# A change to a kernel

A Trainium2 kernel in Tile. Each change is traced through the code before it is run; then its result is given, and at the end why.

## The inputs

From the reference program:

~~~python
D_MODEL = 2048
BATCH = 1
SEQ = 256
DEPTH = 2
N_A = DEPTH // 2
N_B = DEPTH - N_A
EPS = 1e-6
D_FF = 4 * D_MODEL
GLA_HEADS = 4
GLA_DK = (D_MODEL // 2) // GLA_HEADS
GLA_DV = D_MODEL // GLA_HEADS
GLA_GATE_RANK = 16
GLA_GATE_TAU = 16.0
GLA_CHUNK = 64
GLA_QK = GLA_HEADS * GLA_DK
GLA_VV = GLA_HEADS * GLA_DV
GLA_IN = 2 * GLA_QK + 2 * GLA_VV + GLA_GATE_RANK
SWA_HEAD_DIM = 64
SWA_Q_HEADS = D_MODEL // SWA_HEAD_DIM
SWA_KV_HEADS = SWA_Q_HEADS // 8
SWA_GROUP = SWA_Q_HEADS // SWA_KV_HEADS
SWA_WINDOW = 128
SWA_BLOCK = 128
kernel_name = "yoco_gla_swa_sink_hybrid"
_drawn_inputs = setup_inputs
def setup_inputs(seed: int = 0) -> dict:
    key = jax.random.key(seed)
    ks = jax.random.split(key, 20)
    n = jax.random.normal
    f = jnp.float32
    D = D_MODEL
    kvw = SWA_KV_HEADS * SWA_HEAD_DIM
    return {
        "x": n(ks[0], (BATCH, SEQ, D), f),
        "norm_mix": 1.0 + 0.02 * n(ks[1], (DEPTH, D), f),
        "norm_mlp": 1.0 + 0.02 * n(ks[2], (DEPTH, D), f),
        "mlp_w1": n(ks[3], (DEPTH, D, D_FF), f) * D ** -0.5,
        "mlp_w2": n(ks[4], (DEPTH, D_FF, D), f) * D_FF ** -0.5,
        "a_w_in": n(ks[5], (N_A, D, GLA_IN), f) * D ** -0.5,
        "a_w_g2": n(ks[6], (N_A, GLA_GATE_RANK, GLA_QK), f) * GLA_GATE_RANK ** -0.5,
        "a_b_g": 0.1 * n(ks[7], (N_A, GLA_QK), f),
        "a_g_o": 1.0 + 0.02 * n(ks[8], (N_A, GLA_DV), f),
        "a_w_o": n(ks[9], (N_A, GLA_VV, D), f) * GLA_VV ** -0.5,
        "kv_norm": 1.0 + 0.02 * n(ks[10], (D,), f),
        "kv_w_k": n(ks[11], (D, kvw), f) * D ** -0.5,
        "kv_w_v": n(ks[12], (D, kvw), f) * D ** -0.5,
        "kv_g_k": 1.0 + 0.02 * n(ks[13], (SWA_HEAD_DIM,), f),
        "b_w_q": n(ks[14], (N_B, D, SWA_Q_HEADS * SWA_HEAD_DIM), f) * D ** -0.5,
        "b_g_q": 1.0 + 0.02 * n(ks[15], (N_B, SWA_HEAD_DIM), f),
        "b_sinks": 0.5 * n(ks[16], (N_B, SWA_Q_HEADS), f),
        "b_w_o": n(ks[17], (N_B, SWA_Q_HEADS * SWA_HEAD_DIM, D), f) * D ** -0.5,
    }
def setup_inputs(seed=0):
    import zlib
    import numpy as np
    out = dict(_drawn_inputs(seed))
    spreads = {}
    factors = {'a_g_o': 5.132, 'kv_norm': 8.0, 'kv_g_k': 8.0, 'b_g_q': 8.0, 'b_sinks': 34.54}
    for name, (base, spread) in spreads.items():
        noise = np.random.default_rng([zlib.crc32(name.encode()), seed]).standard_normal(out[name].shape)
        drawn = base * np.exp(spread * noise) if base else spread * noise
        out[name] = __import__('jax').numpy.asarray(drawn.astype(out[name].dtype))
    for name, factor in factors.items():
        out[name] = (out[name] * factor).astype(out[name].dtype)
    return out
~~~

## The kernel

This version passes the check below. Parts that the changes do not touch are left out, as marked.

~~~python
from contextlib import ExitStack
import concourse.bass as bass
import concourse.tile as tile
from concourse import mybir
from concourse.masks import make_identity
from concourse._compat import with_exitstack
F32 = mybir.dt.float32
F32R = mybir.dt.float32r
I32 = mybir.dt.int32
AF = mybir.ActivationFunctionType
ALU = mybir.AluOpType
AX = mybir.AxisListType
PSUM = bass.MemoryType.PSUM
P = 128
T = 256
NT = T // P
D = 2048
KT = D // P
C = 512
NC4 = D // C
EPS = 1e-6
H = 4
DK = 256
DV = 512
RANK = 16
TAU = 16.0
GLR0 = 6144
LEVELS = (64, 32, 16, 8, 4, 2, 1)
HD = 64
NEG = -1.0e30
WS = 3
WHL = 4
WPRI = 60
QPRI = 100
LV = 2
WARM = 11
CS = 13
RS = 4
MX = 2
SQ = (3, 2)
ATT = (5, 3), (10, 8), (11, 10)
ATT_LAST = (5, 3), (10, 8), (11, 10)
@with_exitstack
def yoco_kernel(ctx: ExitStack, tc: tile.TileContext, x, norms, mlp_w1, mlp_w2, a_w_in, w_glr, w_gate, a_g_o, a_w_o,
                kv_w_k, kv_w_v, kv_g_k, b_w_q, b_g_q, b_sinks, b_w_o, out):
    nc = tc.nc
    const = ctx.enter_context(tc.tile_pool(name="const", bufs=1))
    xp = ctx.enter_context(tc.tile_pool(name="xp", bufs=NC4))
    actp = ctx.enter_context(tc.tile_pool(name="actp", bufs=8))
    wp = ctx.enter_context(tc.tile_pool(name="wp", bufs=2))
    sm = ctx.enter_context(tc.tile_pool(name="sm", bufs=2))
    ps = {tag: ctx.enter_context(tc.tile_pool(name=f"ps_{tag}", bufs=n, space=PSUM))
          for tag, n in (("tp", 2), ("ms", 2), ("acc", 4))}
    def bank(shape, tag, dtype=F32):
        return ps[tag].tile(shape, dtype, name=tag, tag=tag)
    def small():
        return bank([P, C], "ms")
    due, now = {}, [0]
    def later(n, fn):
        due.setdefault(now[0] + n, []).append(fn)
    def tick():
        now[0] += 1
        for fn in due.pop(now[0], ()):
            fn()
    def mm(o, l, r, start=True, stop=True, **kw):
        nc.tensor.matmul(o, lhsT=l, rhs=r, start=start, stop=stop, **kw)
    ident = const.tile([P, P], F32, name="ident")
    make_identity(nc, ident)
    identr = const.tile([P, P], F32R, name="identr")
    nc.vector.tensor_copy(out=identr, in_=ident)
    ones = const.tile([P, P], F32, name="ones")
    nc.gpsimd.memset(ones, 1.0)
    gT = const.tile([P, 5 * KT], F32, name="gT")
    with tc.high_priority(offset=WPRI):
        nc.scalar.dma_start(out=gT, in_=norms)
    G_MIX0, G_MIX1, G_MLP0, G_MLP1, G_KV = (gT[:, KT * i:KT * (i + 1)] for i in range(5))
    idle = bank([P, P], "ms")
    for _ in range(WARM):
        mm(idle, ones, ones)
    warm = const.tile([P, 1], F32, name="warm")
    nc.scalar.copy(out=warm, in_=ones[:, 0:1])
    mhalf = const.tile([P, 8], F32, name="mhalf")
    nc.gpsimd.memset(mhalf, -0.5)
    def halve(ws, o=C, n=2, between=None):
        whs = [wp.tile([P, 2, C], F32R, name="wh", tag="wh", bufs=WHL) for _ in range(2)]
        wl = wp.tile([P, 4, C], F32R, name="wl", tag="wl", bufs=WS)
        with tc.high_priority(offset=WPRI):
            for k in range(0, 4, n):
                wh = whs[k // 2]
                js, ks = slice(k % 2, k % 2 + n), slice(k, k + n)
                with ExitStack() as order:
                    if between:
                        for ins in between(k):
                            order.enter_context(tc.issue_after(ins.ins))
                    h = nc.scalar.copy(out=wh[:, js, :o], in_=ws[:, ks, :o])
                    l = nc.vector.tensor_sub(out=wl[:, ks, :o], in0=ws[:, ks, :o], in1=wh.bitcast(F32)[:, js, :o])
                if between:
                    last[:] = h, l
        return [(whs[k // 2][:, k % 2], wl[:, k]) for k in range(4)]
    def split_w(parts, step=4, queue=nc.sync, between=None):
        ws = wp.tile([P, 4, C], F32, name="ws", tag="ws", bufs=WS)
        with tc.high_priority(offset=WPRI):
            for k in range(0, 4, step):
                ks = slice(k, k + step)
                o = 0
                for ap in parts:
                    n = ap.shape[1]
                    queue.dma_start(out=ws[:, ks, o:o + n],
                                    in_=ap[k * P:(k + step) * P].rearrange("(k p) n -> p k n", p=P))
                    o += n
        return halve(ws, o, min(step, 2), between)
    def piece(w, col, n=C):
        return lambda kq: [w[kq * C:(kq + 1) * C, col:col + n]]
    def gemm_mov(src, act, evac, step=4):
        accs = []
        def run(kq):
            if kq == 0:
                accs.extend(bank([P, C], "acc") for _ in range(NT))
            halves = split_w(src(kq), step)
            ah, al, _ = act[kq]
            for k in range(4):
                wh, wl = halves[k]
                for t in reversed(range(NT)):
                    tt = slice(t * P, (t + 1) * P)
                    st, sp = kq == 0 and k == 0, kq == 3 and k == 3
                    mm(accs[t], ah[:, k, tt], wh, st, False, skip_group_check=True)
                    mm(accs[t], ah[:, k, tt], wl, False, False, skip_group_check=True)
                    mm(accs[t], al[:, k, tt], wh, False, sp, skip_group_check=True)
                if k == 1:
                    tick()
            tick()
            if kq == 3:
                for t in reversed(range(NT)):
                    evac(t, accs[t])
        return run
    def gemm_sta(src, act, evac, widths=(P, P, P, P), step=4, first=(nc.sync,)):
        nf = len(widths)
        accs = []
        def run(kq):
            if kq == 0:
                accs.extend(bank([P, 2, T], "acc") for _ in range((nf + 1) // 2))
            halves = split_w(src(kq), step, *(() if kq else first))
            ah, al, _ = act[kq]
            for k in range(4):
                wh, wl = halves[k]
                for f in range(nf):
                    st, sp = kq == 0 and k == 0 and f % 2 == 0, kq == 3 and k == 3
                    o = accs[f // 2][:widths[f], f % 2, :]
                    fs = slice(f * P, f * P + widths[f])
                    mm(o, wh[:, fs], ah[:, k], st, False, skip_group_check=True)
                    mm(o, wl[:, fs], ah[:, k], False, False, skip_group_check=True)
                    mm(o, wh[:, fs], al[:, k], False, sp, skip_group_check=True)
                if k == 1:
                    tick()
            tick()
            if kq == 3:
                for b, acc in enumerate(accs):
                    evac(b, acc)
        return run
    wide_tags = [("acc",) * 4, ("tp", "ms", "tp", "ms")]
    def gemm_wide(src, act, evac, last=False):
        accs = []
        tags = wide_tags[0]
        wide_tags.reverse()
        def run(kq):
            if kq == 0:
                accs.extend(bank([P, 2, T], tag) for tag in tags)
            halves = split_w(src(kq))
            ah, _, a = act[kq]
            order = [(k, f) for k in range(4) for f in range(4)]
            if kq == 0:
                order = [(k, 2 * h + f) for h in range(2) for k in range(4) for f in range(2)]
            if last and kq == 3:
                order = [(k, f) for f in range(4) for k in range(4)]
            for i, (k, f) in enumerate(order):
                wh, wl = (w[:, f * P:(f + 1) * P] for w in halves[k])
                mm(accs[f].rearrange("p u t -> p (u t)"), wh, a[:, k].rearrange("p u t -> p (u t)"),
                   kq == 0 and k == 0, False, skip_group_check=True)
                mm(accs[f][:, 1], wl, ah[:, k], False, kq == 3 and k == 3, skip_group_check=True)
                if i == 7:
                    tick()
                if last and kq == 3 and k == 3:
                    evac(f, accs[f])
            tick()
            if kq == 3 and not last:
                for f in range(4):
                    evac(f, accs[f])
        return run
    def go_all(run):
        for kq in range(4):
            run(kq)
    def new_act():
        a = actp.tile([P, 4, 2, T], F32R, name="act", tag="act")
        return a[:, :, 0], a[:, :, 1], a
    def scaled(act, kt, src, gcol):
        ah, al, _ = act
        h = nc.scalar.activation(out=ah[:, kt], in_=src, func=AF.Copy, scale=gcol)
        l = nc.vector.scalar_tensor_tensor(out=al[:, kt], in0=src, scalar=gcol, in1=ah.bitcast(F32)[:, kt],
                                           op0=ALU.mult, op1=ALU.subtract)
        return h, l
    def rsqrt(o, v, src, mul, n):
        nc.vector.tensor_scalar(out=v, in0=src, scalar1=mul, scalar2=EPS, op0=ALU.mult, op1=ALU.add)
        nc.gpsimd.tensor_tensor(out=o, in0=v, in1=mhalf[:, :n], op=ALU.pow)
    def along(rb, r):
        pt = small()
        for t in range(NT):
            rw = sm.tile([P, P], F32, name="rw", tag="rw")
            nc.vector.tensor_scalar(out=rw, in0=ones, scalar1=r[:, t:t + 1], scalar2=None, op0=ALU.mult)
            mm(pt[:, t * P:(t + 1) * P], rw, ident)
        nc.scalar.copy(out=rb, in_=pt[:, :T])
    def twice(rb):
        return rb.rearrange("p (o n) -> p o n", o=1).broadcast_to([P, 2, T])
    xt = [xp.tile([P, 4, T], F32, name="xt", tag="xt") for c in range(NC4)]
    act0 = []
    def load_x(c):
        for k in range(0, 4, 2):
            r = c * C + k * P
            with tc.high_priority(offset=WPRI):
                nc.sync.dma_start(out=xt[c][:, k:k + 2], in_=x[r:r + 2 * P].rearrange("(k p) t -> p k t", p=P))
        act0.append(new_act())
        if c:
            for kt in range(4):
                scaled_x(c, kt)
    def scaled_x(c, kt):
        return scaled(act0[c], kt, xt[c][:, kt], G_MIX0[:, c * 4 + kt:c * 4 + kt + 1])
    def scaled_x0(k):
        if k % 2 == 0:
            with ExitStack() as order:
                for ins in last:
                    order.enter_context(tc.issue_after(ins.ins))
                scaled_x(0, k)
                last[:] = scaled_x(0, k + 1)
        return last
    last = []
    rstd = sm.tile([P, NT], F32, name="rstd", tag="rstd")
    rb = sm.tile([P, T], F32, name="rb", tag="rb")
    ga = ExitStack()
    gp = ga.enter_context(tc.tile_pool(name="gp", bufs=1))
    ss = gp.tile([P, 2, T], F32, name="ss")
    rbq = gp.tile([P, T], F32, name="rbq")
    rb4, rbq4 = (a.rearrange("p (o t n) -> p o t n", o=1, t=NT).broadcast_to([P, 2, NT, P]) for a in (rb, rbq))
    sqx = []
    def square_x(c):
        if c % 2 == 0:
            sqx.append(actp.tile([P, 2, 4, T], F32, name="sqx", tag="act"))
        nc.scalar.activation(out=sqx[c // 2][:, c % 2], in_=xt[c], func=AF.Square)
    def sum_x():
        a, b = sqx
        nc.vector.tensor_add(out=a, in0=a, in1=b)
        nc.vector.tensor_add(out=a[:, 0], in0=a[:, 0], in1=a[:, 1])
        nc.vector.tensor_add(out=ss, in0=a[:, 0, :2], in1=a[:, 0, 2:])
        nc.vector.tensor_add(out=ss[:, 0], in0=ss[:, 0], in1=ss[:, 1])
    def norm_x():
        pt = small()
        for t in range(NT):
            mm(pt[:, t:t + 1], ss[:, 0, t * P:(t + 1) * P], ones[:, 0:1])
        v = sm.tile([P, NT], F32, name="rv", tag="rv")
        rsqrt(rstd, v, pt[:, :NT], 1.0 / D, NT)
    def rstd_x():
        for c in range(NC4):
            later(2 + c // 2, lambda c=c: square_x(c))
        later(5, sum_x)
        later(7, norm_x)
        later(8, lambda: along(rb, rstd))
        later(8, lambda: nc.scalar.mul(out=rbq, in_=rb, mul=DK ** -0.5))
    g2 = ga.enter_context(tc.tile_pool(name="g2", bufs=2))
    cum = gp.tile([P, NT, P], F32, name="cum")
    nc.gpsimd.memset(cum, 1.0 / TAU)
    for t, sign in enumerate((1, -1)):
        nc.gpsimd.affine_select(out=cum[:, t], in_=cum[:, t], compare_op=ALU.is_ge, fill=0.0, base=0,
                                pattern=[[sign, P]], channel_multiplier=-sign)
    masks = {}
    for s in LEVELS:
        nb = P // (2 * s)
        m = gp.tile([P, NT, nb], F32, name=f"mask{s}")
        nc.gpsimd.memset(m, 1.0)
        for t in range(NT):
            nc.gpsimd.affine_select(out=m[:, t], in_=m[:, t], compare_op=ALU.is_ge, fill=0.0, base=-s * t,
                                    pattern=[[-2 * s, nb]], channel_multiplier=1)
            nc.gpsimd.affine_select(out=m[:, t], in_=m[:, t], compare_op=ALU.is_ge, fill=0.0, base=s * t + s - 1,
                                    pattern=[[2 * s, nb]], channel_multiplier=-1)
        masks[s] = m
    go = gp.tile([P, DV], F32, name="go")
    nc.gpsimd.dma_start(out=go, in_=a_g_o[0].rearrange("(o n) -> o n", o=1).broadcast_to([P, DV]))
    wgh = gp.tile([P, 1024], F32R, name="wgh")
    wgl = g2.tile([P, 1024], F32R, name="wgl", tag="mlev")
    zin = gp.tile([P, T], F32R, name="zin")
    def load_gate():
        wg = g2.tile([P, 1024], F32, name="wg", tag="mlev")
        nc.gpsimd.dma_start(out=wg, in_=w_gate)
        nc.scalar.copy(out=wgh, in_=wg)
        nc.vector.tensor_sub(out=wgl, in0=wg, in1=wgh.bitcast(F32))
    def glr(acc, n):
        ws = wp.tile([P, KT, P], F32, name="ws", tag="ws", bufs=WS)
        nc.sync.dma_start(out=ws, in_=w_glr.rearrange("(k p) n -> p k n", p=P))
        for j in range(2):
            js = slice(8 * j, 8 * j + 8)
            wh = wp.tile([P, 8, P], F32R, name="wh", tag="wh", bufs=WHL)
            nc.scalar.copy(out=wh, in_=ws[:, js])
            nc.vector.tensor_sub(out=wh[:, :, 64:96], in0=ws[:, js, 64:96], in1=wh.bitcast(F32)[:, :, 64:96])
            for k in range(8):
                kt = 8 * j + k
                mm(acc.rearrange("p u t -> p (u t)"), wh[:, k],
                   act0[kt // 4][2][:, kt % 4].rearrange("p u t -> p (u t)"), kt == 0, kt == KT - 1)
                if kt % 4 == 3:
                    tick()
        def evac():
            z = g2.tile([P, T], F32, name="z", tag="og")
            nc.scalar.copy(out=z, in_=acc[:, 1])
            nc.vector.tensor_add(out=z, in0=acc[:, 0], in1=z)
            nc.vector.tensor_mul(out=z, in0=z, in1=rb)
            nc.gpsimd.memset(z[96:128], 1.0)
            nc.scalar.copy(out=zin, in_=z)
            nc.vector.tensor_sub(out=zin[32:64], in0=z[32:64], in1=zin.bitcast(F32)[32:64])
        later(n, evac)
    la = actp.tile([P, NT, 1024], F32, name="la", tag="act")
    bT, qT, kTt = (actp.tile([P, 2, NT, 4, P], F32, name=n, tag="act") for n in ("bT", "qT", "kTt"))
    la, bT, qT, kTt = ([a[:, i] for i in range(2)] for a in (la, bT, qT, kTt))
    AT = gp.tile([P, 3, H, P], F32, name="AT")
    nc.gpsimd.memset(AT, 0.0)
    def gate(t, hh):
        cs = slice(hh * C, (hh + 1) * C)
        zp = bank([P, C], "ms")
        for i, w in enumerate((wgh, wgl)):
            mm(zp, zin[:, t * P:(t + 1) * P], w[:, cs], i == 0, i == 1)
        e = g2.tile([P, C], F32, name="e", tag="og")
        nc.scalar.activation(out=e, in_=zp, func=AF.Abs)
        nc.scalar.activation(out=e, in_=e, func=AF.Exp, scale=-1.0)
        nc.scalar.activation(out=e, in_=e, func=AF.Ln, bias=1.0)
        nc.vector.scalar_tensor_tensor(out=la[t][:, cs], in0=zp, scalar=0.0, in1=e, op0=ALU.min, op1=ALU.subtract)
    def two(a, b):
        return a[:, :, 2 * b:2 * b + 2].rearrange("p t c n -> p c t n")
    def cumsum(c2):
        bp = bank([P, 2, NT, P], "ms")
        for j in range(2):
            for t in range(NT):
                mm(bp[:, j, t, :], la[t][:, (2 * c2 + j) * P:(2 * c2 + j + 1) * P], cum[:, t])
        nc.scalar.copy(out=two(bT[c2 // 2], c2 % 2), in_=bp)
    def half(a, s, first, width):
        if width:
            o, ot, last = (0, s, [1, s]) if first else (s, -s, [1, s])
        else:
            o, ot, last = s - 1, 1, [0, s]
        return bass.AP(a.tensor, a.offset + o, [list(a.ap[0]), [4 * P + ot, NT], [2 * s, 4 * P // (2 * s)], last])
    def level(s, hp):
        b, q, k = bT[hp], qT[hp], kTt[hp]
        m = g2.tile([P, 2, 4 * P], F32, name="mlev", tag="mlev")
        mk = m[:, 0].rearrange("p (b t n) -> p t b n", t=NT, n=s)
        mq = m[:, 1].rearrange("p (t b n) -> p t b n", t=NT, n=s)
        ref = half(b, s, True, 0)
        nc.vector.tensor_sub(out=mq, in0=half(b, s, False, s), in1=ref)
        if s > 1:
            nc.gpsimd.tensor_sub(out=mk, in0=ref, in1=half(b, s, True, s))
            nc.scalar.activation(out=m, in_=m, func=AF.Exp)
            nc.gpsimd.tensor_mul(out=mk, in0=mk, in1=half(k, s, True, s))
        else:
            nc.scalar.activation(out=m[:, 1], in_=m[:, 1], func=AF.Exp)
            nc.gpsimd.tensor_copy(out=mk, in_=half(k, s, True, s))
        nc.vector.tensor_mul(out=mq, in0=mq, in1=half(q, s, False, s))
        later(LV, lambda: level_gram(s, hp, m))
    def level_gram(s, hp, m):
        nb = P // (2 * s)
        gp_ = bank([P, 2, NT, nb, s], "ms")
        for h in range(2):
            for d in range(2):
                c = 2 * h + d
                mm(gp_[:, h].rearrange("p t b n -> p (t b n)"), m[:, 0, c * P:(c + 1) * P],
                   m[:, 1].rearrange("p (t c n) -> p t c n", t=NT, c=4)[:, :, c], d == 0, d == 1)
        for t in range(NT):
            dst = AT[:, t, 2 * hp:2 * hp + 2, :].rearrange("p h (b u n) -> p h b u n", u=2, n=s)[:, :, :, 1 - t]
            mk = masks[s][:, t].rearrange("p (o b q) -> p o b q", o=1, q=1).broadcast_to([P, 2, nb, s]).bitcast(I32)
            nc.vector.copy_predicated(out=dst, mask=mk, data=gp_[:, :, t])
    def diag(hp):
        gp_ = bank([P, NT, 2, P], "ms")
        for t in range(NT):
            for h in range(2):
                for d in range(2):
                    mm(gp_[:, t, h], kTt[hp][:, t, 2 * h + d], qT[hp][:, t, 2 * h + d], d == 0, d == 1)
        mk = ident.rearrange("p (o n) -> p o n", o=1).broadcast_to([P, 2, P]).bitcast(I32)
        for t in range(NT):
            nc.vector.copy_predicated(out=AT[:, t, 2 * hp:2 * hp + 2], mask=mk, data=gp_[:, t])
    def cross(hp):
        b, q, k = bT[hp], qT[hp], kTt[hp]
        m = g2.tile([P, NT, 4, P], F32, name="mlev", tag="mlev")
        ref = b[:, 0, :, P - 1:P].broadcast_to([P, 4, P])
        nc.vector.tensor_sub(out=m[:, 0], in0=ref, in1=b[:, 0])
        nc.scalar.activation(out=m[:, 0], in_=m[:, 0], func=AF.Exp)
        nc.scalar.activation(out=m[:, 1], in_=b[:, 1], func=AF.Exp)
        nc.gpsimd.tensor_mul(out=m[:, 0], in0=m[:, 0], in1=k[:, 0])
        nc.vector.tensor_mul(out=m[:, 1], in0=m[:, 1], in1=q[:, 1])
        def gram():
            gp_ = bank([P, 2, P], "ms")
            for h in range(2):
                for d in range(2):
                    mm(gp_[:, h], m[:, 0, 2 * h + d], m[:, 1, 2 * h + d], d == 0, d == 1)
            nc.scalar.copy(out=AT[:, 2, 2 * hp:2 * hp + 2], in_=gp_)
        later(LV, gram)
    w_in = a_w_in[0]
    def gemm_k(c, step=4, first=(nc.sync,)):
        def evac_k(b, acc):
            def scale():
                nc.vector.tensor_mul(out=two(kTt[c], b), in0=acc.rearrange("p c (t n) -> p c t n", t=NT), in1=rb4)
            later(7 if c == 0 else 1, scale)
        return gemm_sta(piece(w_in, 1024 + c * C), act0, evac_k, step=step, first=first)
    def gemm_q(c):
        def evac_q(b, acc):
            nc.vector.tensor_mul(out=two(qT[c], b), in0=acc.rearrange("p c (t n) -> p c t n", t=NT), in1=rbq4)
        return gemm_sta(piece(w_in, c * C), act0, evac_q)
    def levels(hp, n):
        later(4, lambda: diag(hp))
        for i, s in enumerate(LEVELS):
            later(n + 2 * i, lambda s=s: level(s, hp))
        later(n + 2 * len(LEVELS), lambda: cross(hp))
    run = gemm_k(0, step=1, first=(nc.scalar, scaled_x0))
    for c in range(NC4):
        load_x(c)
        if c == NC4 - 1:
            rstd_x()
        run(c)
    later(3, load_gate)
    glr(bank([P, 2, T], "tp"), 3)
    for hh in range(2):
        for t in range(NT):
            later(6 + 2 * hh + t, lambda t=t, hh=hh: gate(t, hh))
    for c2 in range(4):
        later(CS + c2, lambda c2=c2: cumsum(c2))
    go_all(gemm_q(0))
    levels(0, CS - 6)
    go_all(gemm_k(1))
    go_all(gemm_q(1))
    levels(1, 1)
    vs, gs = {}, {}
    def mix(h, t, act):
        op = bank([P, DV], "ms")
        if t == 0:
            mm(op, AT[:, 0, h], vs[h, 0])
        else:
            mm(op, AT[:, 2, h], vs[h, 0], True, False)
            mm(op, AT[:, 1, h], vs[h, 1], False, True)
        junk = sm.tile([P, C], F32, name="junk", tag="junk", bufs=1)
        ov = sm.tile([P, 2], F32, name="ov", tag="ov")
        nc.scalar.activation(out=junk, in_=op, func=AF.Square, accum_out=ov[:, 0:1])
        rsqrt(ov[:, 1:2], ov[:, 0:1], ov[:, 0:1], 1.0 / DV, 1)
        og = g2.tile([P, DV], F32, name="og", tag="og")
        nc.vector.scalar_tensor_tensor(out=og, in0=op, scalar=ov[:, 1:2], in1=gs[h, t], op0=ALU.mult, op1=ALU.mult)
        oh = g2.tile([P, DV], F32R, name="oh", tag="oh")
        ol = g2.tile([P, DV], F32R, name="ol", tag="ol")
        nc.scalar.copy(out=oh, in_=og)
        nc.gpsimd.tensor_sub(out=ol, in0=og, in1=oh.bitcast(F32))
        def flip():
            tt = slice(0, P) if t == 0 else slice(T - 1, P - 1, -1)
            for src, dst in ((oh, act[0]), (ol, act[1])):
                tp = bank([P, 4, P], "tp", F32R)
                for k in range(4):
                    nc.tensor.transpose(out=tp[:, k, :], in_=src[:, k * P:(k + 1) * P], identity=identr)
                nc.scalar.copy(out=dst[:, :, tt], in_=tp.bitcast(F32))
        later(MX, flip)
    acto = [None] * H
    def mix_head(h, t):
        if t == 0:
            acto[h] = new_act()
        mix(h, t, acto[h])
    for h in range(H):
        def evac_v(t, acc, h=h):
            v = g2.tile([P, DV], F32, name="v", tag="v", bufs=4)
            nc.scalar.activation(out=v, in_=acc, func=AF.Copy, scale=rstd[:, t:t + 1])
            vs[h, t] = v
        def evac_r(t, acc, h=h):
            g = g2.tile([P, DV], F32, name="g", tag="g", bufs=4)
            nc.scalar.activation(out=g, in_=acc, func=AF.Silu, scale=rstd[:, t:t + 1])
            nc.gpsimd.tensor_mul(out=g, in0=g, in1=go)
            gs[h, t] = g
        go_all(gemm_mov(piece(w_in, 2048 + h * C), act0, evac_v))
        go_all(gemm_mov(piece(w_in, 4096 + h * C), act0, evac_r))
        for t in range(NT):
            later(2 + t, lambda h=h, t=t: mix_head(h, t))
    xs = [None] * NC4
    def turn_x(c):
        tps = [bank([P, 4, P], "tp") for _ in range(NT)]
        for t in range(NT):
            src = xt[c][:, :, :P]
            if t:
                src = g2.tile([P, 4, P], F32, name="xr", tag="og")
                nc.scalar.copy(out=src, in_=xt[c][:, :, T - 1:P - 1:-1])
            for k in range(4):
                nc.tensor.transpose(out=tps[t][:, k, :], in_=src[:, k], identity=ident)
        xs[c] = xp.tile([P, NT, C], F32, name="xs", tag="xt")
        for t in range(NT):
            nc.scalar.copy(out=xs[c][:, t], in_=tps[t].rearrange("p k n -> p (k n)"))
    def back(c, b):
        tp = bank([P, 2, NT, P], "tp")
        for j in range(2):
            for t in range(NT):
                nc.tensor.transpose(out=tp[:, j, t], in_=xs[c][:, t, (2 * b + j) * P:(2 * b + j + 1) * P],
                                    identity=ident)
        return tp.rearrange("p j t n -> p j (t n)")
    def operands(acts, gains, c, b):
        tp = back(c, b)
        for a, g in zip(acts, gains):
            if b == 0:
                a[c] = new_act()
            for j in range(2):
                kt = 2 * b + j
                scaled(a[c], kt, tp[:, j], g[:, c * 4 + kt:c * 4 + kt + 1])
    def add_to(c, acts, gains, sq, r):
        def evac(t, acc):
            nc.vector.tensor_add(out=xs[c][:, t], in0=acc, in1=xs[c][:, t])
            if not gains:
                return
            junk = sm.tile([P, C], F32, name="junk", tag="junk", bufs=1)
            nc.scalar.activation(out=junk, in_=xs[c][:, t], func=AF.Square, accum_out=sq[:, t, c:c + 1])
            if t == 0:
                for b in range(2):
                    later(1 + b, lambda b=b: operands(acts, gains, c, b))
                if c == NC4 - 1:
                    later(1, lambda: rstd_of(r, sq))
        return evac
    def new_norm():
        return (sm.tile([P, NT, NC4], F32, name="sq", tag="sq"), sm.tile([P, NT], F32, name="rstd", tag="rstd"))
    def rstd_of(r, sq):
        v = sm.tile([P, 2, NT], F32, name="rv", tag="rv")
        nc.vector.tensor_reduce(out=v[:, 0], in_=sq, axis=AX.X, op=ALU.add)
        rsqrt(r, v[:, 1], v[:, 0], 1.0 / D, NT)
    def residual(w, act, gains, first=False):
        sq, r = new_norm()
        acts = [{} for _ in gains]
        runs = [gemm_mov(piece(w, c * C), act, add_to(c, acts, gains, sq, r)) for c in range(NC4)]
        if first:
            for c in range(2):
                later(1 + 2 * c, lambda c=c: turn_x(c))
        for c, kq in ((0, 0), (0, 1), (1, 0), (1, 1), (0, 2), (1, 2)):
            runs[c](kq)
        assert not due
        if first:
            for c in (2, 3):
                later(c, lambda c=c: turn_x(c))
        for c, kq in ((0, 3), (1, 3)):
            runs[c](kq)
        for c in (2, 3):
            go_all(runs[c])
        return acts, r
    (actm,), rm = residual(a_w_o[0], acto, (G_MLP0,), True)
    ga.close()
    def mlp(w1, w2, act, r, gains):
        mx = ExitStack()
        mp = mx.enter_context(tc.tile_pool(name="mp", bufs=2))
        rb = sm.tile([P, T], F32, name="rb", tag="rb")
        later(RS + 2, lambda: along(rb, r))
        rb2 = twice(rb)
        sq, nr = new_norm() if gains else (None, None)
        acts = [{} for _ in gains]
        wide_tags.sort()
        vs = [mp.tile([P, C], F32, name=f"v{n}", bufs=1) for n in range(2)]
        def pause():
            pt = small()
            for i in range(2):
                mm(pt[:, i:i + 1], ident, ones[:, 0:1])
        def new_ops():
            pairs = [actp.tile([P, 2, 2, 4, P], F32R, name="ops", tag="act") for _ in range(2)]
            return [t[:, i] for t in pairs for i in range(2)] + \
                [mp.tile([P, 2, 4, P], F32R, name=f"op{i}", bufs=1) for i in range(3)]
        def combine(op, odd, uf):
            ua, ub = (uf[c] for c in sorted(uf)[-2:]) if odd else (uf[max(uf)], None)
            def half(i, a):
                nc.scalar.copy(out=op[i][:, 0], in_=a)
                nc.vector.tensor_sub(out=op[i][:, 1], in0=a, in1=op[i].bitcast(F32)[:, 0])
            def less(a, b):
                e = mp.tile([P, 4, P], F32, name="e", tag="e")
                nc.vector.tensor_sub(out=e, in0=a, in1=b)
                return e
            if not odd:
                half(0, ua[:, :, :P])
                half(6, less(ua[:, :, :P], ua[:, :, P:]))
                return
            e = less(ua[:, :, P:], ub[:, :, P:])
            s = less(ua[:, :, :P], e)
            half(4, e)
            half(2, less(ub[:, :, :P], s))
            half(5, s)
            half(1, ub[:, :, :P])
            half(3, ub[:, :, P:])
        def seven(w, n, op, us, g, final, acts, gains, sq, nr):
            c0, c1 = 2 * n, 2 * n + 1
            x11, x21, x12, x22 = (xs[c][:, t] for c in (c0, c1) for t in range(NT))
            v = vs[n]
            def block(i, j):
                return w[i * C:(i + 1) * C, (c0 + j) * C:(c0 + j + 1) * C]
            def load(pool, tag, bufs, i, j):
                ws = pool.tile([P, 4, C], F32, name=tag, tag=tag, bufs=bufs)
                with tc.high_priority(offset=WPRI):
                    nc.sync.dma_start(out=ws, in_=block(i, j).rearrange("(k p) n -> p k n", p=P))
                return ws
            def more(ws, i, j):
                with tc.high_priority(offset=WPRI):
                    nc.gpsimd.dma_start(out=ws, in_=block(i, j).rearrange("(k p) n -> p k n", p=P), accum_op=ALU.add)
            banks = {}
            def use(b):
                if b in banks:
                    return banks[b], False
                banks[b] = bank([P, C], {"D": "tp", "E": "ms", "F": "ms"}.get(b, "acc"))
                return banks[b], True
            def product(b, o, ws):
                p, st = use(b)
                halves = halve(ws)
                for k in range(4):
                    wh, wl = halves[k]
                    mm(p, op[o][:, 0, k], wh, st and k == 0, False, skip_group_check=True)
                    mm(p, op[o][:, 0, k], wl, False, False, skip_group_check=True)
                    mm(p, op[o][:, 1, k], wh, False, k == 3, skip_group_check=True)
                tick()
                return p
            def plain(i, j, b0, b1, apart=False):
                halves = split_w([block(i, j)])
                ah, al, _ = us[i]
                ps_ = [use(b) for b in (b0, b1)]
                order = [(k, t) for k in range(4) for t in range(NT)]
                for n, (k, t) in enumerate(sorted(order, key=lambda kt: kt[1]) if apart else order):
                    wh, wl = halves[k]
                    p, st = ps_[t]
                    tt = slice(t * P, (t + 1) * P)
                    mm(p, ah[:, k, tt], wh, st and k == 0, False, skip_group_check=True)
                    mm(p, ah[:, k, tt], wl, False, False, skip_group_check=True)
                    mm(p, al[:, k, tt], wh, False, k == 3, skip_group_check=True)
                    if n % 4 == 3:
                        tick()
            add = lambda o, p: nc.vector.tensor_add(out=o, in0=p, in1=o)
            sub = lambda o, p: nc.vector.tensor_sub(out=o, in0=o, in1=p)
            def done(c):
                if not gains:
                    return
                for t in range(NT):
                    junk = sm.tile([P, C], F32, name="junk", tag="junk", bufs=1)
                    nc.scalar.activation(out=junk, in_=xs[c][:, t], func=AF.Square, accum_out=sq[:, t, c:c + 1])
                turn.append(c)
                for b in range(2):
                    later(2 + b, lambda b=b: operands(acts, gains, c, b))
                if len(turn) == NC4:
                    later(1, lambda: rstd_of(nr, sq))
# ... lines 639 to 675 left out
        for g in range(4):
# ... lines 677 to 680 left out
            for c in range(NC4):
# ... lines 682 to 686 left out
                def evac_u(f, acc, c=c, ms=ms):
                    if f % 2 == 0:
                        ms[0] = mp.tile([P, 2, T], F32, name="m", tag="m")
                    if f == 0:
                        uf[c] = mp.tile([P, 4, T], F32, name="u", tag="u")
# ... lines 692 to 712 left out
                def evac_x(f, acc, c=c):
                    d = xt[c][:, f]
                    for u in (1, 0):
                        nc.vector.tensor_add(out=d, in0=acc[:, u], in1=d)
                    r = c * C + f * P
                    nc.sync.dma_start(out=out[r:r + P], in_=d)
# ... lines 719 to 724 left out
    def last_x(c, b, mp):
        if b == 0:
            xt[c] = mp.tile([P, 4, T], F32, name="xt", tag="u")
        nc.scalar.copy(out=xt[c][:, 2 * b:2 * b + 2], in_=back(c, b))
    (actk, actq), rstd = mlp(mlp_w1[0], mlp_w2[0], actm, rm, (G_KV, G_MIX1))
    sa = ExitStack()
    sp = sa.enter_context(tc.tile_pool(name="sp", bufs=1))
    s2 = sa.enter_context(tc.tile_pool(name="s2", bufs=2))
    own = sp.tile([P, P], F32, name="own")
# ... lines 734 to 736 left out
    bias0 = sp.tile([P, P], F32, name="bias0")
# ... lines 738 to 740 left out
    ownT = sp.tile([P, P], F32, name="ownT")
# ... lines 742 to 744 left out
    prevT = sp.tile([P, P], F32, name="prevT")
    nc.gpsimd.tensor_sub(out=prevT, in0=ones, in1=ownT)
    nsink = sp.tile([P, 32], F32, name="nsink")
    nc.gpsimd.dma_start(out=nsink, in_=b_sinks.broadcast_to([P, 32]))
    nc.gpsimd.tensor_scalar(out=nsink, in0=nsink, scalar1=-1.0, scalar2=None, op0=ALU.mult)
    gk = sp.tile([P, 2, HD], F32, name="gk")
    nc.gpsimd.dma_start(out=gk[:, 0], in_=kv_g_k.rearrange("(o n) -> o n", o=1).broadcast_to([P, HD]))
    nc.gpsimd.dma_start(out=gk[:, 1], in_=b_g_q.broadcast_to([P, HD]))
    gkq = sp.tile([P, 1, HD], F32, name="gkq")
    later(4, lambda: nc.vector.scalar_tensor_tensor(out=gkq[:, 0], in0=gk[:, 0], scalar=HD ** -0.5, in1=gk[:, 1],
                                                    op0=ALU.mult, op1=ALU.mult))
    def rows(m, n):
        return m.rearrange("p (o n) -> p o n", o=1).broadcast_to([P, n, P])
    kh = sp.tile([P, 4, NT, P], F32R, name="kh")
    kl = sp.tile([P, 4, NT, P], F32R, name="kl")
    vv = sp.tile([P, NT, 4, HD], F32, name="vv")
    def head_norm(acc, n, t):
        sq = s2.tile([P, n, HD], F32, name="hsq", tag="hsq")
        nc.scalar.activation(out=sq, in_=acc, func=AF.Square, scale=rstd[:, t:t + 1])
        hv = s2.tile([P, 2, 8], F32, name="hv", tag="hv")
        nc.vector.tensor_reduce(out=hv[:, 0, :n], in_=sq, axis=AX.X, op=ALU.add)
        rsqrt(hv[:, 1, :n], hv[:, 0, :n], hv[:, 0, :n], 1.0 / HD, n)
        return hv[:, 1, :n]
    def flip(src, n, dst):
        for i in range(0, n, 4):
            tp = bank([P, 4, P], "tp", F32R)
            for j in range(4):
                nc.tensor.transpose(out=tp[:, j, :], in_=src(i + j), identity=identr)
            nc.scalar.copy(out=dst(i), in_=tp.bitcast(F32))
    def evac_kv(t, acc):
# ... lines 775 to 777 left out
        kn = s2.tile([P, 4, 1, HD], F32, name="kn", tag="kn")
# ... lines 779 to 782 left out
        khl = s2.tile([P, 2, 4, 2, HD], F32R, name="khl", tag="qhl")
        kn2 = kn.broadcast_to([P, 4, 2, HD])
        nc.scalar.copy(out=khl[:, 0], in_=kn2)
# ... lines 786 to 791 left out
    def evac_q2(g):
        def evac(t, acc):
            a = acc.rearrange("p (h d) -> p h d", d=HD)
            qhl = s2.tile([P, 8, 2, HD], F32R, name="qhl", tag="qhl")
            with tc.high_priority(offset=QPRI):
                nc.scalar.copy(out=qhl[:, :, 0], in_=a)
                nc.vector.tensor_sub(out=qhl[:, :, 1], in0=a, in1=qhl.bitcast(F32)[:, :, 0])
            f = s2.tile([P, 8], F32, name="f", tag="f")
            nc.gpsimd.tensor_mul(out=f, in0=head_norm(a, 8, t), in1=rstd[:, t:t + 1].broadcast_to([P, 8]))
            q = s2.tile([P, 8, P], F32R, name="qTt", tag="qTt")
            later(SQ[t], lambda: flip(lambda i: qhl[:, i].rearrange("p a d -> p (a d)"), 8, lambda i: q[:, i:i + 4]))
            qTs[g, t] = q, f
# ... lines 804 to 819 left out
    def softmax(g, t, sc):
        f = qTs[g, t][1]
        st = s2.tile([P, 4, 8], F32, name="st", tag="st")
        nmx, es, su, rd = (st[:, i] for i in range(4))
# ... lines 824 to 835 left out
    def masked(t, sc):
        scp = sc.rearrange("p (a f) n -> p f a n", f=2)
        pos = []
        for f in range(2):
# ... lines 840 to 842 left out
            po = s2.tile([P, 4, P], F32, name="po", tag="po")
# ... lines 844 to 846 left out
            else:
                pv = s2.tile([P, 4, P], F32, name="pv", tag="pv")
# ... lines 849 to 852 left out
    def weighted(g, t, pos):
        if acta[g] is None:
            acta[g] = new_act()
        ah, al, _ = acta[g]
        ops = bank([P, 4, P], "ms")
        for f in range(2):
            for i, (p, w) in enumerate(pos[f]):
                mm(ops[f * HD:(f + 1) * HD], vv[:, w, g], p, i == 0, i == t)
        tt = slice(t * P, (t + 1) * P)
        nc.scalar.copy(out=ah[:, :, tt], in_=ops)
        nc.vector.tensor_sub(out=al[:, :, tt], in0=ops, in1=ah.bitcast(F32)[:, :, tt])
    def attend(g):
        sc, pos = {}, {}
        def a(t):
            sc[t] = s2.tile([P, 8, P], F32, name="sc", tag="sc")
            scores(g, t, sc[t])
            softmax(g, t, sc[t])
        def b(t):
            pos[t] = masked(t, sc[t])
# ... lines 872 to 882 left out
_INS = ["x", "norms", "mlp_w1", "mlp_w2", "a_w_in", "w_glr", "w_gate", "a_g_o", "a_w_o", "kv_w_k", "kv_w_v", "kv_g_k",
        "b_w_q", "b_g_q", "b_sinks", "b_w_o"]
_OUTS = [((D, T), "float32")]
# ... lines 886 to 898 left out
def kernel(**inputs):
# ... lines 900 to 906 left out
    for name, a in _layout(inputs).items():
        arrays[f"in_{name}_dram"] = a
        args.append(nc.dram_tensor(f"in_{name}_dram", a.shape, _mybir.dt.from_np(a.dtype), kind="ExternalInput").ap())
    for i, (shape, dtype) in enumerate(_OUTS):
        dt = _mybir.dt.from_np(_np.dtype(dtype))
        args.append(nc.dram_tensor(f"out_{i}_dram", shape, dt, kind="ExternalOutput").ap())
# ... lines 913 to 917 left out
~~~

## The check

Each version is built for the chip and then run in the instruction-level simulator with its race detector on. The run must end, and the outputs must be finite and agree with the reference within bounds. A version can fail by a data race, a semaphore race, a deadlock, NaN or inf, wrong values, a read of memory that it has not written, or a refusal by the build. The simulator fills memory that was never written with NaN and refuses most reads of bytes that still belong to an earlier tile. Tile gives a tile its slot at its first write; tiles of one tag take their slots in the order in which the code first writes them, while other ready work may be reordered; a deadlock over slots is found when the kernel is built.

## Change 1, to the kernel above

~~~diff
--- before.py
+++ after.py
@@ -236,8 +236,10 @@
     rb = sm.tile([P, T], F32, name="rb", tag="rb")
     ga = ExitStack()
     gp = ga.enter_context(tc.tile_pool(name="gp", bufs=1))
-    ss = gp.tile([P, 2, T], F32, name="ss")
-    rbq = gp.tile([P, T], F32, name="rbq")
+    wx = gp.tile([P, 4, C], F32, name="wx")
+    wx_ = wx.rearrange("p k n -> p (k n)")
+    wgh, ss, rbq = wx_[:, :1024].bitcast(F32R), wx_[:, 1024:1536].rearrange("p (a t) -> p a t", a=2), wx_[:, 1536:1792]
+    zin = wx_[:, 1792:].bitcast(F32R)
     rb4, rbq4 = (a.rearrange("p (o t n) -> p o t n", o=1, t=NT).broadcast_to([P, 2, NT, P]) for a in (rb, rbq))
     sqx = []
     def square_x(c):
@@ -282,9 +284,7 @@
         masks[s] = m
     go = gp.tile([P, DV], F32, name="go")
     nc.gpsimd.dma_start(out=go, in_=a_g_o[0].rearrange("(o n) -> o n", o=1).broadcast_to([P, DV]))
-    wgh = gp.tile([P, 1024], F32R, name="wgh")
     wgl = g2.tile([P, 1024], F32R, name="wgl", tag="mlev")
-    zin = gp.tile([P, T], F32R, name="zin")
     def load_gate():
         wg = g2.tile([P, 1024], F32, name="wg", tag="mlev")
         nc.gpsimd.dma_start(out=wg, in_=w_gate)
@@ -455,6 +455,125 @@
                     nc.tensor.transpose(out=tp[:, k, :], in_=src[:, k * P:(k + 1) * P], identity=identr)
                 nc.scalar.copy(out=dst[:, :, tt], in_=tp.bitcast(F32))
         later(MX, flip)
+    xh, comb = {}, {}
+    def normed(b, *cs):
+        bs = slice(2 * b, 2 * b + 2)
+        us = []
+        for c in cs:
+            if b == 0:
+                xh[c] = new_act()
+            u = g2.tile([P, 2, T], F32, name="xu", tag="oh")
+            for j in range(2):
+                kt = 2 * b + j
+                nc.vector.scalar_tensor_tensor(out=u[:, j], in0=xt[c][:, kt], scalar=G_MIX0[:, c * 4 + kt:c * 4 + kt + 1],
+                                               in1=rb, op0=ALU.mult, op1=ALU.mult)
+            ah, al, _ = xh[c]
+            nc.scalar.copy(out=ah[:, bs], in_=u)
+            nc.vector.tensor_sub(out=al[:, bs], in0=u, in1=ah.bitcast(F32)[:, bs])
+            us.append(u)
+        if cs[0]:
+            return
+        if b == 0:
+            pair = actp.tile([P, 2, 2, 4, P], F32R, name="cmb", tag="act")
+            comb["es"] = [pair[:, i] for i in range(2)] + \
+                [g2.tile([P, 2, 4, P], F32R, name="cmb1", tag="mlev") for i in range(2)]
+        ua, ub = us
+        es, sf = (g2.tile([P, 2, 2, P], F32, name="xe", tag="ol") for _ in range(2))
+        sub = lambda o, i, j: nc.vector.tensor_sub(out=o, in0=i, in1=j)
+        sub(es[:, 0], ua[:, :, P:], ub[:, :, P:])
+        sub(es[:, 1], ua[:, :, :P], es[:, 0])
+        sub(sf[:, 0], ub[:, :, :P], es[:, 1])
+        sub(sf[:, 1], ua[:, :, :P], ua[:, :, P:])
+        for o, e in zip(comb["es"], (es[:, 0], es[:, 1], sf[:, 0], sf[:, 1])):
+            nc.scalar.copy(out=o[:, 0, bs], in_=e)
+            sub(o[:, 1, bs], e, o.bitcast(F32)[:, 0, bs])
+    def seven_vr(h):
+        banks = {}
+        def use(b):
+            if b in banks:
+                return banks[b], False
+            banks[b] = bank([P, C], "tp" if b == "D" else "acc")
+            return banks[b], True
+        def block(i, j):
+            c = (2048, 4096)[j] + h * C
+            return w_in[i * C:(i + 1) * C, c:c + C].rearrange("(k p) n -> p k n", p=P)
+        def load(i, j):
+            ws = wp.tile([P, 4, C], F32, name="ws", tag="ws", bufs=WS)
+            with tc.high_priority(offset=WPRI):
+                nc.sync.dma_start(out=ws, in_=block(i, j))
+            return ws
+        def more(o, a):
+            with tc.high_priority(offset=WPRI):
+                nc.vector.tensor_add(out=o, in0=o, in1=a)
+        def dma_more(i, j):
+            with tc.high_priority(offset=WPRI):
+                nc.gpsimd.dma_start(out=wx, in_=block(i, j), accum_op=ALU.add)
+        def token(c, t):
+            return [a[:, :, t * P:(t + 1) * P] for a in xh[c][:2]]
+        e5, s2, s4, e7 = ([o[:, 0], o[:, 1]] for o in comb["es"])
+        def product(b, o, ws):
+            p, st = use(b)
+            halves = halve(ws)
+            for k in range(4):
+                wh, wl = halves[k]
+                mm(p, o[0][:, k], wh, st and k == 0, False, skip_group_check=True)
+                mm(p, o[0][:, k], wl, False, False, skip_group_check=True)
+                mm(p, o[1][:, k], wh, False, k == 3, skip_group_check=True)
+            tick()
+            return p
+        def plain(i, j, b0, b1):
+            halves = halve(load(i, j))
+            ps_ = [use(b) for b in (b0, b1)]
+            for k in range(4):
+                wh, wl = halves[k]
+                for t in range(NT):
+                    p, st = ps_[t]
+                    a, l = token(i, t)
+                    mm(p, a[:, k], wh, st and k == 0, False, skip_group_check=True)
+                    mm(p, a[:, k], wl, False, False, skip_group_check=True)
+                    mm(p, l[:, k], wh, False, k == 3, skip_group_check=True)
+                if k % 2:
+                    tick()
+        add = lambda o, i, j: nc.vector.tensor_add(out=o, in0=i, in1=j)
+        sub = lambda o, i, j: nc.vector.tensor_sub(out=o, in0=i, in1=j)
+        v = g2.tile([P, C], F32, name="vp", tag="vp", bufs=1)
+        for t in range(NT):
+            vs[h, t] = g2.tile([P, DV], F32, name="v", tag="v", bufs=4)
+            gs[h, t] = g2.tile([P, DV], F32, name="g", tag="g", bufs=4)
+        x11, x21, x12, x22 = vs[h, 0], vs[h, 1], gs[h, 0], gs[h, 1]
+        def silu(g):
+            nc.scalar.activation(out=g, in_=g, func=AF.Silu)
+            nc.gpsimd.tensor_mul(out=g, in0=g, in1=go)
+        with tc.high_priority(offset=WPRI):
+            nc.sync.dma_start(out=wx, in_=block(0, 0))
+        p = product("A", token(0, 0), wx)
+        dma_more(0, 1)
+        nc.scalar.mul(out=v, in_=p, mul=-1.0)
+        plain(2, 1, "E", "F")
+        y = load(1, 1)
+        product("E", s4, y)
+        b12 = load(0, 1)
+        more(b12, y)
+        p = product("C", e7, b12)
+        nc.scalar.copy(out=x22, in_=p)
+        plain(3, 1, "E", "F")
+        p = product("D", e5, wx)
+        dma_more(1, 1)
+        nc.scalar.copy(out=x21, in_=p)
+        plain(2, 0, "A", "C")
+        plain(3, 0, "A", "C")
+        add(v, product("D", s2, wx), v)
+        add(x12, banks["E"], v)
+        silu(x12)
+        sub(x22, v, x22)
+        add(x22, banks["F"], x22)
+        silu(x22)
+        sub(x21, x21, v)
+        b21 = load(1, 0)
+        more(wx, b21)
+        product("A", token(1, 0), b21)
+        nc.scalar.copy(out=x11, in_=banks["A"])
+        add(x21, product("C", token(1, 1), wx), x21)
     acto = [None] * H
     def mix_head(h, t):
         if t == 0:
@@ -470,8 +589,14 @@
             nc.scalar.activation(out=g, in_=acc, func=AF.Silu, scale=rstd[:, t:t + 1])
             nc.gpsimd.tensor_mul(out=g, in0=g, in1=go)
             gs[h, t] = g
-        go_all(gemm_mov(piece(w_in, 2048 + h * C), act0, evac_v))
-        go_all(gemm_mov(piece(w_in, 4096 + h * C), act0, evac_r))
+        if h < 2:
+            if h == 2 - 1:
+                for n, fn in ((3, (0, 0, 1)), (6, (1, 0, 1)), (11, (0, 2)), (12, (1, 2)), (13, (0, 3)), (14, (1, 3))):
+                    later(n, lambda fn=fn: normed(*fn))
+            go_all(gemm_mov(piece(w_in, 2048 + h * C), act0, evac_v))
+            go_all(gemm_mov(piece(w_in, 4096 + h * C), act0, evac_r))
+        else:
+            seven_vr(h)
         for t in range(NT):
             later(2 + t, lambda h=h, t=t: mix_head(h, t))
     xs = [None] * NC4
~~~

### Trace

1. The diff, hunk by hunk.
 - Hunk 1: `ss` and `rbq` become views of one `wx` tile in `gp` (8192 B per partition). `wgh` and `zin` become bitcast views of it.
 - Hunk 2: drops the separate `wgh` and `zin` tiles.
 - Hunk 3: adds `normed`, using tags `oh`, `ol`, `mlev` (pool `g2`) and `act`. Adds `seven_vr`, using banks acc and tp, tags `ws`, `vp`, `v`, `g`, and an accumulating DMA into `wx`.
 - Hunk 4: heads 0 and 1 keep `gemm_mov`. Head 1 schedules `normed` at ticks 3, 6, 11, 12, 13, 14. Heads 2 and 3 call `seven_vr`.

2. Views in `wx`. Columns 0..1023 are `wgh`, 1024..1535 `ss`, 1536..1791 `rbq`, 1792..2047 `zin`: 2048 words, with no overlap. `ss` is written by `sum_x` before `norm_x`, `rbq` by `nc.scalar.mul(out=rbq, ...)`, `wgh` by `load_gate`, and `zin` by the copy in `glr`'s evac. The old four tiles took 4096+2048+1024+1024 = 8192 B, so `gp` does not grow; `vp` adds 2048 B. `wx` is overwritten only in head 2, after the gates and `evac_q` have read the views, and Tile orders those accesses on the one tile.

3. Is the seven-product algebra right? With A the tokens and B the weights, `es[:,0]` = A21-A22 (e5), `es[:,1]` = A11-A21+A22 (s2), `sf[:,0]` = A12-s2 (s4), `sf[:,1]` = A11-A21 (e7). `wx` goes B11, then B11+B12, then +B22, then +B21.
 - v = -A11B11 + e5(B11+B12) + s2(B11+B12+B22) = A11B12 + s2·B22.
 - x12 = s4·B22 + v = A11B12 + A12B22.
 - x22 = v - e7(B12+B22) = A21B12 + A22B22.
 - x11 takes A11B11 + A12B21.
 - x21 = e7(B12+B22) + A22(sum of all four) + e5(B11+B12) - v = A21B11 + A22B21.
 Every sign works without negated weights, and K blocks 2 and 3 come in through `plain`. `normed` multiplies by `rb`, so the missing `rstd` scale in the evacuations is accounted for.

4. PSUM reuse. A, C and D are read and then accumulated again with start False. The Trainium skill's PSUM page allows a synchronised read in the middle of a group, and the bits stay set until the next `first_mm` on that bank. A, E, F, C fill the four acc banks, and D takes one of the two tp banks. Head 1's flips fall at ticks 4 and 5 of `seven_vr(2)`, and D first appears after tick 7, so they do not collide.

5. Operand legality. The accumulating DMA is issued from gpsimd, where the Trainium skill's DMA page places accumulation. No new gpsimd compute op has a PSUM operand. Each new Vector op has at most one PSUM input. Nothing illegal here.

6. `mlev` for `cmb1`. Both slots are held through head 3. `levels(1, 1)` puts `cross` at tick 15 after `gemm_q(1)` and its gram at 17. Head 0 runs 16 ticks (two gemms of 8), so `normed` at 16+3 = 19 comes after both. `levels(0, 7)` runs out earlier still. Closed by the tick count.

7. `act`, eight slots, counted in code order of first writes. Call N the tick at the end of head 0. At N+3 four slots hold `act0`; the code first writes `xh[0]`, `xh[1]`, then the `cmb` pair. `acto[0]` is obtained in `mix_head` at N+2, but its first write is the copy in `flip`, at N+4. Hence the order in the tag is xh[0], xh[1], cmb, acto[0]. Counts fit: 4+3+1 = 8. `xh[2]` at N+11 follows the last use of `act0[0]` (head 1's second gemm, kq 0, ended at N+10), and `xh[3]` at N+13 follows that of `act0[1]`. The count fits; the order matters in the next step.

8. `oh` and `ol`, two slots each. `later(2 + t, ... mix_head)` for head 0 is registered at N, for N+2 and N+3. `later(n, ... normed)` with n = 3 is registered after it, also for N+3. `MX` is 2, so the flips are emitted at N+4 and N+5. At N+3 the code runs `mix(0,1)`, then `normed(0,0,1)`. By then `oh` of t=0 and t=1 hold both slots, with their transposes still to be emitted; `ol` likewise.
 `normed` writes `xu` for c=0 and `xu` for c=1, both in tag `oh`, and both stay live until `sub(es[:, 0], ua..., ub...)`. Can reordering free them? The first `xu` can take the t=0 slot once the t=0 flip's `oh` transposes have run; these need only `oh` and a tp bank, so they may move ahead. The second `xu` needs the t=1 slot, since the first `xu` is not released before the second exists.

9. Following t=1. Its transposes write a tp bank. Tag tp has 2 buffers, and the t=0 flip takes both: one for `oh`, one for `ol`. Each is released by `nc.scalar.copy(out=dst[:, :, tt], in_=tp...)`, which writes `acto[0]`. That is `acto[0]`'s first write, and by step 7 it comes after `xh[1]` and `cmb` in tag `act`. `xh[1]`'s first write is `nc.scalar.copy(out=ah[:, bs], in_=u)` from the second `xu`. The cycle is:
 - second `xu` waits for `oh` of t=1 to be released;
 - that waits for the t=1 transposes, which wait for a tp bank;
 - the tp bank waits for the t=0 copy into `acto[0]`;
 - that copy waits behind `xh[1]`;
 - `xh[1]` waits for the second `xu`.
 `cmb` repeats it through `xe`, whose first write reads the second `xu`.

10. Is there a way out? A free `act` slot does not help, because the tag's first writes keep code order. The tp bank has no other reader, and the gemm in progress on TensorE uses acc only, so it frees nothing here. The second `normed`, at N+6, is past both flips; only the one at N+3 is caught.

11. Remaining places: the `v` and `g` rings have four slots each, and head 2's first writes (`x22` after the C product, tick 5) follow `mix(1, ...)` at ticks 2 and 3. `acto[3]` first writes after the `xh` tiles have been read for the last time. Nothing more found.

12. Weighing: the algebra, the views and the banks hold. The slot cycle of steps 8 and 9 does not depend on run-time timing, only on tag order and buffer counts, and would be met while the kernel is built. The forecast is a deadlock over slots; the remaining doubt is how far the scheduler can reorder the first writes.

Verdict before the run: it deadlocks (chance of passing: 17 in 100).

### Result

The version deadlocked.

~~~text
DeadlockException: Deadlock detected!
Tile xu_1886 (needed by I-1887, InstTensorScalarPtr from kernel.py::468) is waiting for a slot of tag 'oh' of pool 'g2' (bufs=2); all of that tag's slots are held by oh_1875, xu_1880.
Tile tp_1953 (needed by I-1954, InstMatmult from kernel.py::455) is waiting for a slot of tag 'tp' (without tag= or offset=, a tile's tag is its name) of pool 'ps_tp' (bufs=2); all of that tag's slots are held by tp_1920, tp_1926.
Tile wh_2294 (needed by I-2298, InstTensorCopy from kernel.py::95) is waiting for a slot of tag 'wh' (without tag= or offset=, a tile's tag is its name) of pool 'wp' (bufs=4); all of that tag's slots are held by wh_2208, wh_2230, wh_2231, wh_2293.
Tile ws_2415 (needed by I-2416, InstDMACopy from kernel.py::503) is waiting for a slot of tag 'ws' (without tag= or offset=, a tile's tag is its name) of pool 'wp' (bufs=3); all of that tag's slots are held by ws_2291, ws_2324, ws_2360.
If the tiles on a line above must be live at the same time, raise bufs= for their tag or give some of them another tag.
  line 1038, in kernel: with _tile.TileContext(nc) as tc:
~~~

## Trying a fix

Step 9 found it. `xu_1886` is the second `xu`; `oh_1875`, still waiting for its transposes, and `xu_1880` hold tag 'oh'. Those transposes need `tp_1953`, behind `tp_1920` and `tp_1926`. The 'wh' and 'ws' lines are followers. The first `normed` must come after both flips.

~~~diff
--- before.py
+++ after.py
@@ -592,5 +592,5 @@
         if h < 2:
             if h == 2 - 1:
-                for n, fn in ((3, (0, 0, 1)), (6, (1, 0, 1)), (11, (0, 2)), (12, (1, 2)), (13, (0, 3)), (14, (1, 3))):
+                for n, fn in ((6, (0, 0, 1)), (9, (1, 0, 1)), (11, (0, 2)), (12, (1, 2)), (13, (0, 3)), (14, (1, 3))):
                     later(n, lambda fn=fn: normed(*fn))
             go_all(gemm_mov(piece(w_in, 2048 + h * C), act0, evac_v))
~~~

Flips run at ticks 4 and 5, so `acto[0]` precedes `xh[0]`, and both `oh` and `ol` slots can drain before tick 6. Tag `act` still counts eight: four `act0`, `acto[0]`, `xh[0]`, `xh[1]`, `cmb`. The second round at 9 stays ahead of `xh[2]` at 11. Head 2 takes D after its flips. The hidden risks are SBUF space for `vp` and an error in the seven products; both look smaller than the cured fault. Chance of passing: 83 in 100.

The patched version was refused by the build.

~~~text
DOES NOT COMPILE: [INTERNAL_ERROR] [NCC_INLA001] Unhandled exception with message: === BIR verification failed ===
Reason: Instruction output is consumed by FP32r matmult I-713 but is not rounded to FP32r
Instruction: I-505
Opcode: TensorTensor
Instruction Source: (TensorTensor: I-505)Source Kernel "kernel:"File "kernel.py",line 253
Output index: 0
Argument AP:
Access Pattern: [[2048,128],[1,512]]
Offset: 1024
Memory Location: {wx_115}@SB<0,171264>(128x8192)#Internal DebugInfo: <wx_115||[128, 4, 512]>
[cut]
~~~

### A second try, on top of the first

The deadlock is gone, and a fault it hid now shows. The verifier names writer I-505, a TensorTensor whose output is `wx_115` at offset 1024, count 512: exactly `ss`, which `sum_x` writes as F32. FP32r matmul I-713 is charged with consuming it, yet within `wx` only `wgh` (words 0 to 1023) and `zin` (1792 to 2047) are read as F32R, likely in `gate`. The ranges do not meet, so the rule goes by memory location; hunk 1 put all four into one. The repair must give both F32R operands locations with rounded writes only. Restoring them to `gp` costs 5120 B. Tag `v` has four idle slots of 2048 B until `evac_v`: two halves of `wgh` and `zin` take three. The listing is cut after its memory location.

~~~diff
--- before.py
+++ after.py
@@ -239,6 +239,5 @@
     wx = gp.tile([P, 4, C], F32, name="wx")
     wx_ = wx.rearrange("p k n -> p (k n)")
-    wgh, ss, rbq = wx_[:, :1024].bitcast(F32R), wx_[:, 1024:1536].rearrange("p (a t) -> p a t", a=2), wx_[:, 1536:1792]
-    zin = wx_[:, 1792:].bitcast(F32R)
+    ss, rbq = wx_[:, 1024:1536].rearrange("p (a t) -> p a t", a=2), wx_[:, 1536:1792]
     rb4, rbq4 = (a.rearrange("p (o t n) -> p o t n", o=1, t=NT).broadcast_to([P, 2, NT, P]) for a in (rb, rbq))
     sqx = []
@@ -285,10 +284,14 @@
     go = gp.tile([P, DV], F32, name="go")
     nc.gpsimd.dma_start(out=go, in_=a_g_o[0].rearrange("(o n) -> o n", o=1).broadcast_to([P, DV]))
+    wgh = [g2.tile([P, C], F32R, name="wgh", tag="v", bufs=4) for _ in range(2)]
     wgl = g2.tile([P, 1024], F32R, name="wgl", tag="mlev")
+    zin = g2.tile([P, T], F32R, name="zin", tag="v", bufs=4)
     def load_gate():
         wg = g2.tile([P, 1024], F32, name="wg", tag="mlev")
         nc.gpsimd.dma_start(out=wg, in_=w_gate)
-        nc.scalar.copy(out=wgh, in_=wg)
-        nc.vector.tensor_sub(out=wgl, in0=wg, in1=wgh.bitcast(F32))
+        for i, w in enumerate(wgh):
+            cs = slice(i * C, (i + 1) * C)
+            nc.scalar.copy(out=w, in_=wg[:, cs])
+            nc.vector.tensor_sub(out=wgl[:, cs], in0=wg[:, cs], in1=w.bitcast(F32))
     def glr(acc, n):
         ws = wp.tile([P, KT, P], F32, name="ws", tag="ws", bufs=WS)
@@ -322,6 +325,6 @@
         cs = slice(hh * C, (hh + 1) * C)
         zp = bank([P, C], "ms")
-        for i, w in enumerate((wgh, wgl)):
-            mm(zp, zin[:, t * P:(t + 1) * P], w[:, cs], i == 0, i == 1)
+        for i, w in enumerate((wgh[hh], wgl[:, cs])):
+            mm(zp, zin[:, t * P:(t + 1) * P], w, i == 0, i == 1)
         e = g2.tile([P, C], F32, name="e", tag="og")
         nc.scalar.activation(out=e, in_=zp, func=AF.Abs)
~~~

`wx` is then read by no F32R matmul, while `wgh` and `zin` are written only as F32R. No pool grows: each half is 2048 B, `zin` 1024 B. The gates read all three before the first `v` is evacuated, so the ring drains without a cycle. Other F32R tiles of the change, `xh`, `cmb` and `cmb1`, already have rounded writers. A numerical or race fault in `seven_vr` could still show, since no run has reached it. Chance of passing: 86 in 100.

The patched version passed the check.

The check passes. Both messages are gone: the later ticks cure the slot cycle, and the separate tiles meet the verifier's rule; the patched version was not run on a chip. The patch moves each of the first two `normed` rounds three ticks later and gives up part of the sharing in `wx`. The first try said that the first `normed` "must come after both flips", which is stricter than the traced cycle needs: once the t=0 flip comes first in the code, `acto[0]` precedes `xh[1]` in tag `act`, and the link that closes the cycle is gone. That placement was not run. No run tested 9 for the second round alone. No further place shows.

## Why change 1 failed

Tile hands out the slots of a tag in the code order of first writes, and a slot comes free only after the last use of its tile. A helper that holds two tiles of a two-slot tag at once needs both earlier tiles to be released, and it deadlocks when one of those releases waits, through other tags, for the helper's own writes. Here the release of `oh` of t=1 waited for a tp bank, that bank for the first write of `acto[0]`, and that write for `xh[1]`, which `normed` writes. Before the change only `mix` used `oh` and `ol`, one tile of each per call, so nothing upstream in `act` waited for those slots.

The second rule is the build's: the output of a tensor op such as this TensorTensor, if an FP32r matmul consumes it, must be written rounded to FP32r. The refusal points to its being applied to the whole memory location, even where the unrounded write and the matmul's view do not overlap. I-713 itself is not printed; this is inferred from the code, in which the only F32R matmul reads of `wx` are those of `wgh` and `zin` in `gate`. Before the change `wgh` and `zin` were F32R tiles of their own, written only through F32R outputs, which kept the plain F32 sums away from them.

On a chip. The build stops while the instructions are being ordered, so no program exists and nothing reaches a chip.

The trace in hindsight. The forecast of a deadlock was right, and by the real cause: steps 8 and 9 decided it. The result settles step 12's doubt, since reordering did not free the slots.

The trace missed a second fault, which the deadlock hid. Step 2 checked the views in `wx` for overlap, size and order, but not for the dtype of the writes that share a location with an F32R operand. So "Nothing illegal here" in step 5 and "the views and the banks hold" in step 12 are false for the build: the first try's run was refused over exactly those views.

Step 2 is also false in a detail. It says `wx` "is overwritten only in head 2", but `seven_vr` is called for heads 2 and 3, so head 3 overwrites it too. Its conclusion about order stands, because the views are read before head 2.

Recounts that hold: 8192 B for the four old tiles, D first used after tick 7, and the product algebra. The eight `act` tiles hold as well, and in the patched version `acto[0]` comes first of the four new ones.

To carry over. When a new helper borrows a two-slot tag and needs two of its tiles at once, list the current holders at its tick and follow each release through the other tags, including the code order of first writes, to see whether it leads back to the helper. When tiles are merged into one, check the dtype of every write to the merged tile as well as the overlap of its views.
